# A change to a kernel

A Trainium2 kernel in raw Bass. Each change is traced through the code before it is run; then its result is given, and at the end why.

## The inputs

From the reference program:

~~~python
D_MODEL = 1024
BATCH = 1
SEQ = 1024
DEPTH = 1
HEAD_DIM = 64
FOX_HEADS = 8
DIL_GROUPS = ((128, 1), (512, 4), (2048, 16))
DIL_HEADS_PER_GROUP = 4
DIL_HEADS = DIL_HEADS_PER_GROUP * len(DIL_GROUPS)
D_FF = 4 * D_MODEL
ROPE_THETA = 500000.0
ROPE_DIM = HEAD_DIM // 4
Q_BLOCK = 128
EPS = 1e-6
NEG_INF = -1e30
FOX_W = FOX_HEADS * HEAD_DIM
DIL_W = DIL_HEADS * HEAD_DIM
DIL_OUT_W = DIL_HEADS_PER_GROUP * HEAD_DIM
IN_SPLIT_SIZES = (FOX_W, FOX_W, FOX_W, FOX_HEADS, DIL_W, DIL_W, DIL_W, D_MODEL, D_MODEL)
D_IN = sum(IN_SPLIT_SIZES)
kernel_name = 'hybrid_fox_dilated_gated_block'
_drawn_inputs = setup_inputs
def setup_inputs(seed: int = 0) -> dict:
    key = jax.random.key(seed)
    ks = jax.random.split(key, 12)
    f32 = jnp.float32
    def nrm(k, shape, fan_in):
        return jax.random.normal(k, shape, f32) * (fan_in ** -0.5)
    return {
        'x': jax.random.normal(ks[0], (BATCH, SEQ, D_MODEL), f32),
        'norm_attn_g': 1.0 + 0.02 * jax.random.normal(ks[1], (DEPTH, D_MODEL), f32),
        'w_in': nrm(ks[2], (DEPTH, D_MODEL, D_IN), D_MODEL),
        'b_forget': 2.0 + 0.5 * jax.random.normal(ks[3], (DEPTH, FOX_HEADS), f32),
        'w_branch_a': nrm(ks[4], (DEPTH, FOX_W, D_MODEL), FOX_W),
        'w_branch_b': nrm(ks[5], (DEPTH, DIL_OUT_W, D_MODEL), DIL_OUT_W),
        'w_out': nrm(ks[6], (DEPTH, D_MODEL, D_MODEL), D_MODEL),
        'norm_mlp_g': 1.0 + 0.02 * jax.random.normal(ks[7], (DEPTH, D_MODEL), f32),
        'w_up': nrm(ks[8], (DEPTH, D_MODEL, D_FF), D_MODEL),
        'w_down': nrm(ks[9], (DEPTH, D_FF, D_MODEL), D_FF),
        'norm_final_g': 1.0 + 0.02 * jax.random.normal(ks[10], (D_MODEL,), f32),
    }
def setup_inputs(seed=0):
    import zlib
    import numpy as np
    out = dict(_drawn_inputs(seed))
    spreads = {}
    factors = {'norm_attn_g': 6.822, 'norm_mlp_g': 8.932, 'norm_final_g': 8.483}
    for name, (base, spread) in spreads.items():
        noise = np.random.default_rng([zlib.crc32(name.encode()), seed]).standard_normal(out[name].shape)
        drawn = base * np.exp(spread * noise) if base else spread * noise
        out[name] = __import__('jax').numpy.asarray(drawn.astype(out[name].dtype))
    for name, factor in factors.items():
        out[name] = (out[name] * factor).astype(out[name].dtype)
    return out
~~~

## The kernel

This version passes the check below. Parts that the changes do not touch are left out, as marked.

~~~python
from contextlib import ExitStack
import concourse.bass as bass
from concourse import mybir
ALU = mybir.AluOpType
ACT = mybir.ActivationFunctionType
BF16 = mybir.dt.bfloat16
F32 = mybir.dt.float32
F32R = mybir.dt.float32r
AX_X = mybir.AxisListType.X
P = 128
D = 1024
S = 1024
KC = D // P
HD = 64
HALF = 512
EPS = 1e-6
BIG = 1e30
FOX_HEADS = 8
FOX_W = FOX_HEADS * HD
# ... lines 20 to 22 left out
COL_QB = COL_FA + FOX_HEADS
COL_KB = COL_QB + DIL_W
COL_VB = COL_KB + DIL_W
# ... lines 26 to 30 left out
N_DIL = 2 * len(DILATIONS)
# ... lines 32 to 37 left out
MIX = N_DIL + N_FOX
UP = 16
OUT_ORDER = (0, 4, 1, 5, 2, 6, 3, 7)
NB = UP + 32
P1, P2, P6, P5, P7, P4, P3 = range(7)
def block_products(n):
    if n == 0:
        return [(0, P1), (0, P2), (0, P6), (0, P5)]
    if n <= UP:
        order = [(n, P1), (n - 1, P7), (n - 2, P3), (n, P6), (n - 1, P4), (n, P2), (n, P5)]
        order += [(n - 1, P3)] if n == UP else []
    elif n == UP + 1:
        order = [(n, P1), (n - 1, P7), (n, P6), (n - 1, P4), (n, P2), (n, P5), (n - 1, P3)]
    else:
        order = [(n, P1), (n - 1, P7), (n - 1, P3), (n, P6), (n - 1, P4), (n, P2), (n, P5)]
    return [x for x in order if 0 <= x[0] < NB]
def form_of(n):
    return n if n < UP else UP + (n - UP) // 2
N_FORM = form_of(NB - 1) + 1
def last_use(u, j):
    return PRODUCT[u if u < UP else 2 * u - UP + 1, j]
PRODUCT = {x: i + 1 for i, x in enumerate(x for n in range(NB + 1) for x in block_products(n))}
A_FORMS = [(0, 0), (0, 1), (0, 2), (1, 0), (1, 1)]
for _n in range(1, UP):
    A_FORMS += [(_n + 1, 0), (_n, 2), (_n + 1, 1)]
A_FORMS += [(UP, 2)] + [(u, b) for u in range(UP + 1, N_FORM) for b in range(3)]
A_FORM = {x: i + 1 for i, x in enumerate(A_FORMS)}
H_FORMS = [(w, k) for k in range(3) for w in ("b11", "b21", "t2")]
# ... lines 66 to 71 stand in the diff
         if NB - 4 <= x[0] < NB]
# ... lines 73 to 80 stand in the diff
    c += 1 if pos else 0
    if c < 2 or c > 7:
        return []
    return [(c, j) for j in ((P3,), (P1, P6, P2), (P5,), (P7, P4))[pos]]
# ... lines 85 to 90 left out
def group_out(t, s):
    return next((g for g, steps in enumerate(group_steps(t)) if s - 1 in steps[-1:]), None)
# ... lines 93 to 136 left out
def build(nc, x, g_attn, w_in, b_forget, w_branch, w_out, g_mlp, w_up, w_down, g_final, rope, f_rows, x_mid, hidden, out):
# ... lines 138 to 144 left out
    with ExitStack() as ctx:
# ... lines 146 to 169 left out
        FORM_KB = (64, 80, 96, 0, 16, 32, 48)
# ... lines 171 to 173 left out
        f_acc = at("f_acc", [P, 1024], F32, FORM_KB[P6])
        f_g = at("f_g", [P, 1024], F32, FORM_KB[P6] + 4)
        y_tile = [at(f"y{i}", [P, 1024], F32, FORM_KB[(P2, P5, P7, P4)[i // 2]] + 4 * (i % 2))[:] for i in range(8)]
        ident = sb("ident", [P, P], F32)
# ... lines 178 to 180 left out
        mean_w = sb("mean_w", [P, P], F32)
# ... lines 182 to 188 left out
        xstat = sb("xstat", [P, KC], F32)
        xrstd = sb("xrstd", [P, KC], F32)
# ... lines 191 to 195 left out
        PS = [ctx.enter_context(nc.psum_tensor(f"ps{i}", [P, 1024], F32)) for i in range(4)]
# ... lines 197 to 229 left out
        kp = keep[:, :].rearrange("p (k c) -> p k c", k=KC)
# ... lines 231 to 235 left out
        def ps_bank(i):
            return PS[i // 2][:, (i % 2) * HALF:(i % 2 + 1) * HALF]
# ... lines 238 to 249 left out
        def a_part(n, j, part, k):
            b, i = form_place(j)
            cols = k * P if n < UP else k * 256 + n % 2 * P
# ... lines 253 to 287 left out
        gfin_in = sem("gfin_in")
# ... lines 289 to 381 left out
        c21_ok = sem("c21_ok")
# ... lines 383 to 400 left out
        fin12 = sem("fin12")
        fin22 = sem("fin22")
        fsq = sem("fsq")
        facc = sem("facc")
        fmean = sem("fmean")
        fmean_out = sem("fmean_out")
        froot = sem("froot")
        frstd = sem("frstd")
        ft_done = sem("ft_done")
        y_ok = sem("y_ok")
# ... lines 411 to 413 left out
        def _(sp):
# ... lines 415 to 432 left out
            for c in range(2, CH_OUT):
# ... lines 434 to 436 left out
                cols = ((COL_KB, COL_QB, COL_VB) if t < N_DIL else (FOX_W, 0, 2 * FOX_W) if t < MIX
# ... lines 438 to 466 left out
            def load_form(c, j):
                if c >= 2:
                    sp.wait_ge(done, PRODUCT[UP + 4 * c - 5, j])
                    sp.wait_ge(b_hi, D_FORM[c - 1, j])
                else:
                    sp.wait_ge(done, PRODUCT[UP - 1, P7 if j == P5 else j])
                    if c == 1:
                        sp.wait_ge(b_hi, D_FORM[0, j])
                if j in (P1, P3):
                    for i in range(2):
                        sp.wait_ge((u11_out if j == P1 else u22_out)[i], 16 * (c + 1))
                else:
                    sp.wait_ge({P2: u21_out, P6: t2_out, P5: t1_out, P7: t3_out, P4: t4_out}[j], 16 * (2 * c + 2))
                sp.dma_start(dn_raw[j][:, c % 2, 1, :, :],
                             hidden[2 * c:2 * c + 2, j].rearrange("k p c -> p k c")).then_inc(tile_in[j], 16)
            def store_u22(q):
                sp.wait_ge(u22_ok, q + 1)
                sp.dma_start(hidden[q, P3], u22[q % 2]).then_inc(u22_out[q % 2], 16)
            def store_t(q):
                sp.wait_ge(t_ok, 4 * q + 1)
                sp.dma_start(hidden[q, P7], t3).then_inc(t3_out, 16)
                sp.wait_ge(t_ok, 4 * q + 2)
                sp.dma_start(hidden[q, P6], t2).then_inc(t2_out, 16)
                sp.wait_ge(t_ok, 4 * q + 3)
                sp.dma_start(hidden[q, P5], u12).then_inc(t1_out, 16)
                sp.wait_ge(t_ok, 4 * q + 4)
                sp.dma_start(hidden[q, P4], t4).then_inc(t4_out, 16)
            def store_u21(q):
                sp.wait_ge(u21_ok, q + 1)
                sp.dma_start(hidden[q, P2], u21).then_inc(u21_out, 16)
            def store_u11(q):
                sp.wait_ge(u11_ok, q + 1)
                sp.dma_start(hidden[q, P1], u11[q % 2]).then_inc(u11_out[q % 2], 16)
            def reload(m):
                for i in range(2):
                    sp.wait_ge(x_out[i], 64)
                sp.dma_start(kp[:, m, :], x_mid[m]).then_inc(x_back[m], 16)
# ... lines 504 to 512 left out
            for n in range(KC):
# ... lines 514 to 525 left out
                if n >= 2:
                    sp.wait_ge(x_out[n % 2], 16 * (n // 2))
                sp.wait_ge(resid, n + 1)
                sp.dma_start(x_mid[OUT_ORDER[n]], kp[:, OUT_ORDER[n], :]).then_inc(x_out[n % 2], 16)
            for n in range(UP):
# ... lines 531 to 536 stand in the diff
                    sp.wait_ge(acc_ok, KC + 1)
                elif n == 1:
                    sp.wait_ge(mean_done, 1)
                else:
                    sp.wait_ge(a_lo, A_FORM[n, 2])
                load_a(q, "a21")
                if n == 1:
# ... lines 544 to 570 stand in the diff
            reload(1)
            load_form(0, P3)
            sp.wait_ge(r12_ok, UP)
            reload(3)
            def load_unit(u):
                sp.wait_ge(a_lo, A_FORM[u - 2, 2])
                load_a(u, "a21")
                load_a(u, "a22")
                sp.wait_ge(done, last_use(u - 2, P1))
# ... lines 580 to 592 stand in the diff
            sp.wait_ge(t1_out, 16 * UP)
            sp.wait_ge(t2_out, 16 * UP)
            reload(5)
            sp.wait_ge(u21_out, 16 * UP)
            sp.wait_ge(t4_out, 16 * UP)
            reload(7)
            for j in (P2, P5, P7, P4, P3):
                load_form(1, j)
            for n in range(UP + 3, NB):
                c, pos = divmod(n - UP, 4)
                if pos % 2 and form_of(n) + 2 < N_FORM:
                    load_unit(form_of(n) + 2)
                if pos == 0 and c < 7:
                    for j in D_ORDER:
                        load_form(c + 1, j)
# ... lines 608 to 615 stand in the diff
        def _(pool):
            n = [0]
            def step(ins):
                n[0] += 1
# ... lines 620 to 622 left out
            step(pool.memset(ident[:], 0.0))
# ... lines 624 to 626 left out
            step(pool.memset(mean_w[:], 1.0 / D))
            step(pool.memset(eps_c[:], EPS))
            step(pool.memset(spread_f[:], 0.0))
            settle()
            for m in (ident, ident_b):
# ... lines 632 to 650 left out
        def _(pe):
            def products_by_chunk(ps, w, mv, ready, n0):
                for k in range(KC):
                    pe.wait_ge(ready, n0 + k + 1)
                    for half in range(2):
                        cols = slice(half * HALF, (half + 1) * HALF)
                        for n, (wp, mp) in enumerate(((0, 0), (0, 1), (1, 0))):
                            ins = pe.matmul(ps[:, cols], w(wp, k), mv(mp, k)[:, cols], start=(k == 0 and n == 0),
                                            stop=(k == KC - 1 and n == 2), skip_group_check=True)
                return ins
            def split_products(ps, w, mv, ks):
                ins = None
                for half in range(2):
                    cols = slice(half * HALF, (half + 1) * HALF)
                    for k in range(ks):
                        for n, (wp, mp) in enumerate(((0, 0), (0, 1), (1, 0))):
                            ins = pe.matmul(ps[:, cols], w(wp, k), mv(mp, k)[:, cols],
                                            start=(k == 0 and n == 0), stop=(k == ks - 1 and n == 2))
                return ins
            def w_of(c):
                return lambda part, k: wsp[c % 2][:, part, k * P:(k + 1) * P]
            def h_at(part, k):
                return hspl[:, part, k, :]
            pe.wait_ge(consts, N_CONST)
            for half in range(2):
# ... lines 676 to 685 left out
                cols = slice(half * HALF, (half + 1) * HALF)
# ... lines 687 to 694 left out
            def project(u, g, a, b):
                c = CH0 + 3 * u + g // 2
                cols = slice((g % 2) * HALF, (g % 2 + 1) * HALF)
# ... lines 698 to 714 left out
            def scores(G):
                t, s = divmod(G, STEPS)
                h = s % 2
                tiles = tiles_of(G)
# ... lines 719 to 751 left out
            def out_transpose(i):
# ... lines 753 to 755 left out
                pe.transpose(ot_bank(i), o_nat[:, i % 2, :], ident[:]).then_inc(ot_done, 1)
            def values(G):
                t, s = divmod(G, STEPS)
                tiles = tiles_of(G)
# ... lines 760 to 778 left out
            def mixer_steps(first, last):
                for G in range(first, last + 4):
# ... lines 781 to 790 left out
                    late = G if first else G - 1
# ... lines 792 to 826 left out
            for n in range(6):
# ... lines 828 to 834 left out
                for half in range(2):
                    cols = slice(half * HALF, (half + 1) * HALF)
# ... lines 837 to 843 left out
            def branches(c):
                split_products(PS[2], w_of(c), lambda part, k: br_in[:, part, k, :], 4)
                split_products(PS[3], lambda part, k: wsp[c % 2][:, part, (4 + k) * P:(5 + k) * P],
                               lambda part, k: br_in[:, part, 4 + k, :], 2).then_inc(w_used, 1)
# ... lines 848 to 882 left out
            for n in range(KC):
# ... lines 884 to 894 left out
                else:
                    for k in range(KC):
                        for half in range(2):
                            cols = slice(half * HALF, (half + 1) * HALF)
# ... lines 899 to 906 left out
            def mean_square():
                pe.wait_ge(acc_ok, KC + 1)
                pe.wait_ge(xres, KC)
                for i in range(8):
                    ins = pe.matmul(PS[2][:, i:i + 1], tmp[:, 1, i * P:(i + 1) * P], mean_w[:, 0:1], start=True, stop=True)
                ins.then_inc(mean_done, 1)
            def spread_rstd():
                pe.wait_ge(rstd_ok, 1)
                for i in range(8):
                    ins = pe.matmul(PS[2][:, i * P:(i + 1) * P], xrstd[:, i:i + 1].broadcast_to((P, P)), ident[:],
                                    start=True, stop=True)
                ins.then_inc(rstd_done, 1)
            def b_block(n, j, part, k):
                if n >= UP:
                    return dn_b[j][:, (n - UP) // 4 % 2, part, k, :]
                if j in (P1, P2, P6):
                    return up_b[(P1, P2, P6).index(j)][:, part, k, :]
                return up_t13[k][:, part, j == P7, :] if j in (P5, P7) else up_t4b[:, j == P3, part, k, :]
            def product(n, j):
# ... lines 926 to 929 left out
                if j == P1:
                    if n < 2:
                        pe.wait_ge(resid, KC - 1)
                    else:
                        pe.wait_ge(c21_ok, n - 1)
                elif j == P2 and n < 2:
                    pe.wait_ge(xres, KC)
                elif j in (P2, P6):
                    pe.wait_ge(s1_ok, n + 1)
                elif j == P5:
# ... lines 940 to 945 left out
                elif j == P7:
                    pe.wait_ge(s2_ok, n + 1)
                elif j == P4:
# ... lines 949 to 957 left out
                first = j == P1 or j == P5 and n < UP + 4 or j == P2 and n < 2
                o = bank_b(n) if j == P2 else bank_c(n) if j == P5 else bank_e(n) if j == P3 else bank_a(n)
                ks = 2 if down else 4
                for k in range(ks):
                    if n == 0:
                        pe.wait_ge(hf_lo, H_FORM[{P1: "b11", P2: "b21", P6: "t2", P5: "t13", P7: "t13", P4: "t4b",
                                                  P3: "t4b"}[j], k])
                    for m, (wp, mp) in enumerate(((0, 0), (0, 1), (1, 0))):
# ... lines 966 to 968 left out
            for n in range(NB + 1):
                for q, j in block_products(n):
                    product(q, j)
                    if (q, j) == (0, P6):
# ... lines 973 to 988 stand in the diff
            chain = [0]
            def link(ins):
                chain[0] += 1
                ins.then_inc(achain, 1)
# ... lines 993 to 997 left out
            def square(i):
                act.wait_ge(tile_in[i], 16)
                after(act, x_sq, i)
                act.activation(PS[3][:], x_tile(i), ACT.Square, accum_out=xstat[:, i:i + 1]).then_inc(x_sq, 1)
            def root(half):
                act.wait_ge(x_st, half + 1)
                act.activation(xstat[:, 4 * half:4 * half + 4], xstat[:, 4 * half:4 * half + 4],
                               ACT.Sqrt).then_inc(x_root, 1)
# ... lines 1006 to 1119 left out
            def mixer_steps(first, last):
                for G in range(first, last + 5):
# ... lines 1122 to 1126 left out
                    late = G if first else G - 1
# ... lines 1128 to 1193 left out
            def gates(it, last):
                for n in range(6):
# ... lines 1196 to 1201 left out
                    if last and n == 5:
                        for k in range(KC - 1):
                            act.wait_ge(mixed_ok, k + 1 + PRIME)
                            act.copy(hspl[:, 0, k, :], kp[:, k, :]).then_inc(m_hi, 1)
# ... lines 1206 to 1212 left out
            act.copy(hspl[:, 0, KC - 1, :], kp[:, KC - 1, :]).then_inc(m_hi, 1)
            def scale(n):
# ... lines 1215 to 1221 left out
                act.activation(h_tile(m % 4, m // 4), kp[:, m, :], ACT.Copy, scale=gm_g[:, m:m + 1]).then_inc(h_scaled, 1)
            def square_mid(n):
# ... lines 1224 to 1227 left out
                act.activation(tmp[:, 0, :], kp[:, m, :], ACT.Square).then_inc(sq_ok, 1)
# ... lines 1229 to 1248 left out
            def form_hi(q, b):
# ... lines 1250 to 1253 left out
                if q >= 2:
                    act.wait_ge(done, last_use(q - 2, (P2, P5, P3)[b]))
# ... lines 1256 to 1259 left out
            def copy_s1(q):
                act.wait_ge(done, PRODUCT[q, P1])
# ... lines 1262 to 1268 left out
            def copy_s2(q):
                act.wait_ge(done, PRODUCT[q, P6])
# ... lines 1271 to 1279 left out
            def copy_s3(q):
                act.wait_ge(done, PRODUCT[q, P7])
# ... lines 1282 to 1293 left out
            def square_21(q):
                square_hidden(u21, c21_ok, q + 1, u21_ok)
            def square_11(q):
                square_hidden(u11[q % 2], r11_ok, q + 1, u11_ok)
            def dn_hi(c, j):
                act.wait_ge(tile_in[j], 16 * (c + 2))
                act.copy(dn_b[j][:, c % 2, 0, :, :], dn_raw[j][:, c % 2, 1, :, :]).then_inc(b_hi, 1)
            act.activation(warm_c[:], eps_c[:], ACT.Sqrt)
            for n in range(KC):
# ... lines 1303 to 1305 left out
                act.copy(kp[:, m, :], PS[2 + n % 2][:]).then_inc(xres, 1)
# ... lines 1307 to 1330 left out
            act.activation(xstat[:], xstat[:], ACT.Sqrt).then_inc(mean_root, 1)
# ... lines 1332 to 1335 left out
            act.copy(kp[:, 3, :], PS[2][:]).then_inc(rstd_out, 1)
            square_11(0)
            for n in range(1, UP):
                copy_s1(n)
# ... lines 1340 to 1345 stand in the diff
                    square_12(n - 2)
# ... lines 1347 to 1368 stand in the diff
            copy_s2(UP + 1)
            dn_hi(1, P1)
            form_hi(UP + 1, 2)
            def final_square(i):
                q, what = FINAL[i]
                act.wait_ge({"11": c11_ok, "12": fin12, "21": c21_ok, "22": fin22}[what],
                            {"11": q - UP + 3, "12": q - NB + 5, "21": q + 1, "22": q - NB + 5}[what])
                if i == 0:
                    act.wait_ge(done, PRODUCT[NB - 5, P1])
                after(act, facc, i - 3)
                act.activation(f_sq[:, i % 4, :], dn_out(q, what), ACT.Square).then_inc(fsq, 1)
            for n in range(UP + 2, NB):
# ... lines 1381 to 1396 stand in the diff
                    copy_s2(n)
                for i in final_events(n):
# ... lines 1399 to 1406 stand in the diff
                dve.sem_inc(primed, 1)
            chain = [0]
            def link(ins):
                chain[0] += 1
                ins.then_inc(dchain, 1)
                dve.wait_ge(dchain, chain[0])
            def split_lo(c, half=None):
                cols = slice(0, 1024) if half is None else slice(half * HALF, (half + 1) * HALF)
                dve.wait_ge(w_hi, c + 1)
                ins = dve.tensor_tensor(wsp[c % 2][:, 1, cols], raw[c % 2][:, cols],
                                        wsp[c % 2][:, 0, cols].bitcast(F32), ALU.subtract)
                if half != 0:
                    ins.then_inc(w_lo, 1)
            for half in range(2):
                h4 = slice(4 * half, 4 * half + 4)
                dve.wait_ge(x_sq, 4 * half + 4)
                dve.tensor_scalar(xstat[:, h4], xstat[:, h4], 1.0 / D, EPS, ALU.mult, ALU.add).then_inc(x_st, 1)
                dve.wait_ge(x_root, half + 1)
                dve.reciprocal(xrstd[:, h4], xstat[:, h4]).then_inc(x_rs, 1)
                dve.wait_ge(x_rs, half + 1)
                for i in range(4):
                    t = 4 * half + i
                    dve.tensor_scalar(x_tile(t), x_tile(t), xrstd[:, t:t + 1], None, ALU.mult).then_inc(x_scaled, 1)
# ... lines 1430 to 1433 left out
                for c in range(KC):
# ... lines 1435 to 1437 left out
                    cols = slice(half * HALF, (half + 1) * HALF)
                    dve.scalar_tensor_tensor(out=hspl[:, 1, c, cols], in0=bank, scalar=ga_g[:, c:c + 1],
                                             in1=hspl[:, 0, c, cols].bitcast(F32), op0=ALU.mult,
# ... lines 1441 to 1446 left out
            dve.tensor_scalar(fz, PS[2][0:H8, :], bfor[0:H8, :], None, ALU.add).then_inc(fz_ok, 1)
# ... lines 1448 to 1452 left out
            dve.tensor_tensor_scan(fc, fo, fz, 0.0, ALU.mult, ALU.add).then_inc(fcum_ok, 1)
            dve.wait_ge(consts, N_CONST)
            def rotate(u, which, half, n):
                cols = slice(half * HALF, (half + 1) * HALF)
                x = (k_raw, q_raw(u))[which][:, cols]
                other = v_raw[:, cols]
# ... lines 1459 to 1464 left out
                else:
                    dve.wait_ge(roped, 16 * u + 8 * which + 4 * half + n)
                    if n == 1:
                        ins = dve.tensor_tensor(x, x, rope_c[:, cols], ALU.mult)
                    elif n == 2:
                        ins = dve.tensor_tensor(other, other, rope_s[:, cols], ALU.mult)
                    else:
                        ins = dve.tensor_tensor(x, x, other, ALU.add)
# ... lines 1473 to 1478 left out
            def q_tile(G):
# ... lines 1480 to 1482 left out
                for dst in (0, 64):
                    dve.scalar_tensor_tensor(out=tile_view(q_st[dst:dst + 64, G % 3, 1, :], t),
                                             in0=tile_tokens(q_raw(t)[row:row + 64], t, s // 2), scalar=-QSCALE,
                                             in1=tile_view(q_st[row:row + 64, G % 3, 0, :].bitcast(F32), t),
                                             op0=ALU.mult, op1=ALU.subtract).then_inc(q_lo, 1)
# ... lines 1488 to 1511 left out
            def inverses(G):
                c = column(G)
                dve.wait_ge(exp_done, G + 1)
                dve.reciprocal(rowinv[:, c:c + 1], rowsum[:, c:c + 1]).then_inc(inv_done, 1)
            def outs(G):
# ... lines 1517 to 1521 left out
                dve.scalar_tensor_tensor(out=o_nat[:, i % 2, h * HD:(h + 1) * HD],
                                         in0=pso[:, h * P:h * P + HD], scalar=rowinv[:, c:c + 1],
                                         in1=o_part[:, h, :], op0=ALU.mult, op1=ALU.add).then_inc(on_done, 1)
# ... lines 1525 to 1595 left out
            for n in range(6):
# ... lines 1597 to 1600 left out
                dve.tensor_tensor(one, PS[pair][:], og[:, g, pair * 1024:(pair + 1) * 1024], ALU.mult).then_inc(spr_out, 1)
# ... lines 1602 to 1615 left out
            for n in range(2, 6):
                if n in (3, 5):
# ... lines 1618 to 1621 left out
                    for a in range(2):
                        dve.tensor_tensor(pair[a], pair[a], PS[2 + a][:], ALU.mult).then_inc(gmul, 1)
                    dve.wait_ge(gmul, 2 * m + 2 + PRIME)
                    dve.tensor_tensor(kp[:, m, :], pair[0], pair[1], ALU.add).then_inc(mixed_ok, 1)
                split_lo(C + n + 2)
            def mixed_lo(c):
                dve.wait_ge(m_hi, c + 1)
                dve.tensor_tensor(hspl[:, 1, c, :], kp[:, c, :], hspl[:, 0, c, :].bitcast(F32), ALU.subtract).then_inc(m_lo, 1)
            def gates(it, last):
                for n in range(6):
# ... lines 1632 to 1636 left out
                    if j == 2:
                        dve.wait_ge(w_used, it * 6 + (c + 1))
                        for a in range(2):
                            dve.wait_ge(sig_ok, it * 4 + (2 * m + a + 1) + PRIME)
                            dve.tensor_tensor(tmp[:, a, :], tmp[:, a, :], PS[2 + a][:], ALU.mult).then_inc(gmul, 1)
                        dve.wait_ge(gmul, it * 4 + (2 * m + 2) + PRIME)
                        a0 = it * 2048 + m * 1024
                        dve.tensor_tensor(keep[:, a0:a0 + 1024] if last else keep[:, bass.ds(a0, 1024)], tmp[:, 0, :], tmp[:, 1, :],
                                          ALU.add).then_inc(mixed_ok, 1)
# ... lines 1646 to 1652 left out
            def add(out, a, b, op=ALU.add):
                return dve.tensor_tensor(out, a, b, op)
            def sums(q, ops=(1, 2, 3, 4)):
                a = {x: a_block(q, x) for x in ("a11", "a12", "a21", "a22", "s1", "s2", "s3", "s4")}
                for i in ops:
                    if i == 1:
                        dve.wait_ge(a_in[q % 4], 64 * (q // 4 + 1))
                        if q >= 2:
                            dve.wait_ge(done, last_use(q - 2, P5))
# ... lines 1662 to 1687 left out
            def h_t2a(k):
                dve.wait_ge(h_scaled, 2 * k + 2)
                add(up_t2[:, 1, k, :], h_tile(k, 1)[:, right], h_tile(k, 0)[:, right], ALU.subtract).then_inc(h_sum, 1)
            def h_t2b(k):
                dve.wait_ge(h_sum, 5 * k + 1)
                add(up_t2[:, 1, k, :], up_t2[:, 1, k, :], h_tile(k, 0)[:, left]).then_inc(h_sum, 1)
            def h_t4(k):
                dve.wait_ge(hf_lo, H_FORM["b21", k])
                dve.wait_ge(h_sum, 5 * k + 2)
                add(h_tile(k, 1)[:, left], h_tile(k, 1)[:, left], up_t2[:, 1, k, :], ALU.subtract).then_inc(h_sum, 1)
            def h_t1(k):
# ... lines 1699 to 1701 left out
                add(t[:, left], t[:, right], t[:, left], ALU.subtract).then_inc(h_sum, 1)
            def h_t3(k):
                dve.wait_ge(h_sum, 5 * k + 4)
                t = h_tile(k, 0)
                add(t[:, right], h_tile(k, 1)[:, right], t[:, right], ALU.subtract).then_inc(h_sum, 1)
# ... lines 1707 to 1723 left out
            def add_square(n):
                dve.wait_ge(sq_ok, n + 1)
                dve.wait_ge(acc_ok, n + 1)
                add(tmp[:, 1, :], tmp[:, 1, :], tmp[:, 0, :]).then_inc(acc_ok, 1)
            def residual(n):
# ... lines 1729 to 1731 left out
                add(kp[:, m, :], kp[:, m, :], PS[n % 2][:]).then_inc(resid, 1)
# ... lines 1733 to 1768 left out
            dve.tensor_scalar(xstat[:], PS[2][:, 0:8], EPS, None, ALU.add).then_inc(mean_eps, 1)
            form_lo(1, 1)
            dve.wait_ge(mean_root, 1)
            dve.reciprocal(xrstd[:], xstat[:]).then_inc(rstd_ok, 1)
            for k in range(4):
                h_lo("t4b", k)
            def up_r11(q):
                dve.wait_ge(done, PRODUCT[q, P2])
# ... lines 1777 to 1783 left out
                if q < 2:
                    src = u11[q]
                    dve.wait_ge(s1_ok, q + 1)
                    add(src, bank_b(q), s1[q]).then_inc(c11_ok, 1)
                    dve.wait_ge(c11_ok, q + 1)
                dve.scalar_tensor_tensor(out=u11[q % 2], in0=src, scalar=0.0, in1=rstd_l,
                                         op0=ALU.max, op1=ALU.mult).then_inc(r11_ok, 1)
            def up_c22(q):
                dve.wait_ge(done, PRODUCT[q, P5])
# ... lines 1793 to 1796 left out
                add(u22[q % 2], bank_c(q), s3).then_inc(c22_ok, 1)
            def up_r22(q):
                dve.wait_ge(c22_ok, q + 1)
                dve.scalar_tensor_tensor(out=u22[q % 2], in0=u22[q % 2], scalar=0.0, in1=rstd_r,
                                         op0=ALU.max, op1=ALU.mult).then_inc(r22_ok, 1)
            def up_r21(q):
                dve.wait_ge(done, PRODUCT[q, P4])
# ... lines 1804 to 1808 left out
                dve.scalar_tensor_tensor(out=u21, in0=bank_a(q), scalar=0.0, in1=rstd_l,
                                         op0=ALU.max, op1=ALU.mult).then_inc(c21_ok, 1)
            def up_c12(q):
                dve.wait_ge(done, PRODUCT[q, P3])
                dve.wait_ge(s2_ok, q + 1)
                after(dve, t1_out, 16 * q)
                add(u12, bank_c(q), s2[q % 2]).then_inc(c12_ok, 1)
            def up_r12(q):
                dve.wait_ge(c12_ok, q + 1)
                dve.scalar_tensor_tensor(out=u12, in0=u12, scalar=0.0, in1=rstd_r,
                                         op0=ALU.max, op1=ALU.mult).then_inc(r12_ok, 1)
            def t_sums(q, ops=(1, 2, 3, 4)):
                for i in ops:
                    if i == 1:
                        dve.wait_ge(u22_ok, q + 1)
                        dve.wait_ge(u12_ok, q + 1)
                        after(dve, t3_out, 16 * q)
                        ins = add(t3, u22[q % 2], u12, ALU.subtract)
                    elif i == 2:
                        dve.wait_ge(u11_ok, q + 1)
                        after(dve, t2_out, 16 * q)
                        dve.wait_ge(t_ok, 4 * q + 1)
                        ins = add(t2, t3, u11[q % 2])
                    elif i == 3:
                        ins = add(u12, u12, u11[q % 2], ALU.subtract)
                    else:
                        dve.wait_ge(u21_ok, q + 1)
                        after(dve, t4_out, 16 * q)
                        dve.wait_ge(t_ok, 4 * q + 2)
                        ins = add(t4, u21, t2, ALU.subtract)
                    ins.then_inc(t_ok, 1)
            def dn_lo(c, j):
                dve.wait_ge(b_hi, D_FORM[c, j])
                add(dn_b[j][:, c % 2, 1, :, :], dn_raw[j][:, c % 2, 1, :, :], dn_b[j][:, c % 2, 0, :, :].bitcast(F32),
                    ALU.subtract).then_inc(b_lo, 1)
            def dn_add(n, what):
                j, bank, signal = {"11": (P2, bank_b, c11_ok), "12": (P3, bank_e, c12_ok), "21": (P4, bank_a, c21_ok),
                                   "22": (P7, bank_a, c22_ok)}[what]
# ... lines 1847 to 1850 left out
                add(o, o, bank(n)).then_inc(signal, 1)
            def dn_last(n, what):
                dve.wait_ge(done, PRODUCT[n, P5])
# ... lines 1854 to 1858 left out
                add(o, o, bank_c(n)).then_inc(fin12 if what == "12" else fin22, 1)
            def final_sum(i):
                half = int(FINAL[i][1][1]) - 1
                cols = (left, right)[half]
                dve.wait_ge(fsq, i + 1)
                if i == 0:
                    dve.wait_ge(gfin_in, 16)
                    link(dve.memset(f_acc[:], 0.0))
                else:
                    dve.wait_ge(facc, i)
                add(f_acc[:, cols], f_acc[:, cols], f_sq[:, i % 4, :]).then_inc(facc, 1)
            up_r11(0)
            for n in range(1, UP):
# ... lines 1872 to 1874 left out
                up_r22(n - 1)
                if n >= 2:
                    up_c12(n - 2)
                form_lo(n, 2)
# ... lines 1879 to 1902 stand in the diff
            dn_add(UP, "22")
            form_lo(UP + 1, 0)
            dn_add(UP, "21")
# ... lines 1906 to 1913 stand in the diff
            for n in range(UP + 2, NB + 1):
                forms = dn_forms(n)
# ... lines 1916 to 1925 stand in the diff
                    if more:
                        sums(u, (1,))
                    if n > UP + 2:
                        dn_add(n - 1, "22")
# ... lines 1930 to 1932 left out
                    if more:
                        sums(u, (3, 4))
                    dn_add(n - 1, "21")
                    for x in forms:
# ... lines 1937 to 1943 stand in the diff
                        form_lo(u, 0)
                    dn_add(n - 1, "12")
# ... lines 1946 to 1969 stand in the diff
    from concourse.bass_utils import run_bass_kernel_spmd
    f = {k: np.asarray(v) for k, v in inputs.items()}
    half = HD // 8
    inv = np.power(np.float32(500000.0), -np.arange(half, dtype=np.float32) * np.float32(2.0) / np.float32(2 * half))
# ... lines 1974 to 1976 left out
    for h in range(2):
        for part in range(2):
            rows = slice(h * HD + part * half, h * HD + (part + 1) * half)
            rope[rows, 0] = np.cos(ang)
            rope[rows, 1] = np.sin(ang) * (1.0 if part else -1.0)
# ... lines 1982 to 2004 left out
~~~

## The check

Each version is built for the chip and then run in the instruction-level simulator with its race detector on. The run must end, and the outputs must be finite and agree with the reference within bounds. A version can fail by a data race, a semaphore race, a deadlock, NaN or inf, wrong values, a read of memory that it has not written, or a refusal by the build. The simulator fills memory that was never written with NaN and refuses most reads of bytes that still belong to an earlier tile.

## Change 1, to the kernel above

~~~diff
--- before.py
+++ after.py
@@ -66,6 +66,7 @@
 H_FORMS += [("b11", 3), ("t13", 0), ("t13", 1), ("t13", 2), ("b21", 3), ("t2", 3), ("t13", 3), ("t4b", 0), ("t4b", 1),
             ("t4b", 2), ("t4b", 3)]
 H_FORM = {x: i + 1 for i, x in enumerate(H_FORMS)}
+Y_ORDER = (4, 5, 6, 7, 0, 1, 2, 3)
 D_ORDER = (P1, P6, P2, P5, P7, P4, P3)
 D_FORM = {(c, j): 7 * c + i + 1 for c in range(8) for i, j in enumerate(D_ORDER)}
 FINAL = [x for n in range(NB - 4, NB + 1) for x in ((n - 1, "22"), (n - 1, "12"), (n - 1, "21"), (n, "11"))
@@ -73,8 +74,7 @@
 def final_events(n):
     return [i for i, (q, what) in enumerate(FINAL) if n == (q if what == "11" else q + 1)]
 def dn_forms(n):
-    early = {UP - 1: [(0, P1)], UP: [(0, P6), (0, P2), (0, P5), (0, P7)], UP + 1: [(0, P4), (0, P3), (1, P1)],
-             UP + 2: [(1, P6)], UP + 3: [(1, P2), (1, P5), (1, P7)], UP + 4: [(1, P4), (1, P3)]}
+    early = {UP + 2: [(1, P6)], UP + 3: [(1, P2), (1, P5)], UP + 4: [(1, P7), (1, P4), (1, P3)]}
     if n in early:
         return early[n]
     c, pos = divmod(n - UP, 4)
@@ -531,6 +531,8 @@
                 q = n + 2
                 sp.wait_ge(done, PRODUCT[n, P1])
                 load_a(q, "a11")
+                if n == UP - 1:
+                    load_form(0, P1)
                 if n >= 1:
                     store_u22(n - 1)
                 if n == 0:
@@ -544,27 +546,27 @@
                     sp.wait_ge(hf_lo, H_FORM["t4b", 3])
                 load_a(q, "a22")
                 if n == UP - 1:
-                    load_form(0, P1)
+                    load_form(0, P6)
                 if n >= 2:
                     store_t(n - 2)
                 if n >= 1:
                     store_u21(n - 1)
                 if n == UP - 1:
-                    load_form(0, P6)
+                    load_form(1, P1)
+                    load_form(0, P2)
                 sp.wait_ge(done, PRODUCT[n, P2])
                 load_a(q, "a12")
-                if n == UP - 1:
-                    load_form(0, P2)
                 store_u11(n)
                 if n == 3:
                     reload(0)
-            store_u22(UP - 1)
+            load_form(1, P6)
             load_form(0, P5)
             load_form(0, P7)
+            store_u22(UP - 1)
             sp.wait_ge(c12_ok, UP - 1)
             reload(2)
+            load_form(0, P4)
             store_t(UP - 2)
-            load_form(0, P4)
             store_u21(UP - 1)
             sp.wait_ge(u11_out[0], 16 * (UP // 2))
             sp.wait_ge(u22_out[0], 16 * (UP // 2))
@@ -580,13 +582,11 @@
                 load_a(u, "a11")
                 sp.wait_ge(done, last_use(u - 2, P2))
                 load_a(u, "a12")
-            load_form(1, P1)
             load_unit(UP + 2)
             sp.wait_ge(t_ok, 4 * UP - 1)
             sp.wait_ge(u11_out[1], 16 * (UP // 2))
             reload(4)
             store_t(UP - 1)
-            load_form(1, P6)
             sp.wait_ge(t3_out, 16 * UP)
             sp.wait_ge(u22_out[1], 16 * (UP // 2))
             reload(6)
@@ -608,8 +608,8 @@
                 if n == NB - 4:
                     sp.wait_ge(done, PRODUCT[NB - 5, P6])
                     sp.dma_start(f_g[:], g_final).then_inc(gfin_in, 16)
-            for i in range(8):
-                sp.wait_ge(y_ok, i + 1)
+            for n, i in enumerate(Y_ORDER):
+                sp.wait_ge(y_ok, n + 1)
                 sp.dma_start(out_t[:, i, :], y_tile[i]).then_inc(y_out, 16)
             sp.wait_ge(y_out, 16 * 8)
         @block.gpsimd
@@ -973,16 +973,23 @@
                         mean_square()
                     if (q, j) == (1, P1):
                         spread_rstd()
-            pe.wait_ge(facc, 16)
-            for i in range(8):
-                ins = pe.matmul(PS[0][:, i:i + 1], f_acc[:, i * P:(i + 1) * P], mean_w[:, 0:1], start=True, stop=True)
-            ins.then_inc(fmean, 1)
-            for i in range(8):
-                if i >= 3:
-                    pe.wait_ge(y_ok, i - 2)
+            def final_mean(part):
+                pe.wait_ge(facc, 15 + part)
+                for i in (range(4, 8), range(4))[part]:
+                    ins = pe.matmul(ps_bank(4 + part)[:, i:i + 1], f_acc[:, i * P:(i + 1) * P], mean_w[:, 0:1],
+                                    start=True, stop=True)
+                ins.then_inc(fmean, 1)
+            pe.wait_ge(fin12, 4)
+            for n, i in enumerate(Y_ORDER):
+                if n == 2:
+                    pe.wait_ge(c21_ok, NB)
+                if n >= 3:
+                    pe.wait_ge(y_ok, n - 2)
                 for c in range(KC):
-                    ins = pe.transpose(PS[1 + i % 3][:, c * P:(c + 1) * P], kp[:, c, i * P:(i + 1) * P], ident[:])
+                    ins = pe.transpose(PS[(1, 3, 0)[n % 3]][:, c * P:(c + 1) * P], kp[:, c, i * P:(i + 1) * P], ident[:])
                 ins.then_inc(ft_done, 1)
+                if n < 2:
+                    final_mean(n)
         @block.scalar
         def _(act):
             act.sem_inc(sig_ok, 1)
@@ -1340,6 +1347,8 @@
                 form_hi(n + 1, 0)
                 copy_s3(n - 1)
                 square_22(n - 1)
+                if n == UP - 1:
+                    dn_hi(0, P1)
                 form_hi(n, 2)
                 copy_s2(n)
                 if n >= 2:
@@ -1347,22 +1356,21 @@
                 form_hi(n + 1, 1)
                 square_21(n - 1)
                 if n == UP - 1:
-                    dn_hi(0, P1)
+                    dn_hi(0, P6)
                 square_11(n)
             copy_s1(UP)
-            dn_hi(0, P6)
+            dn_hi(0, P2)
             copy_s3(UP - 1)
             square_22(UP - 1)
             square_12(UP - 2)
-            dn_hi(0, P2)
+            dn_hi(0, P5)
             copy_s2(UP)
-            dn_hi(0, P5)
+            dn_hi(0, P7)
+            square_21(UP - 1)
             form_hi(UP, 2)
-            square_21(UP - 1)
-            dn_hi(0, P7)
+            dn_hi(0, P4)
             copy_s1(UP + 1)
             square_12(UP - 1)
-            dn_hi(0, P4)
             form_hi(UP + 1, 0)
             dn_hi(0, P3)
             form_hi(UP + 1, 1)
@@ -1381,16 +1389,19 @@
                 forms = dn_forms(n)
                 copy_s1(n)
                 if n % 2:
-                    for x in forms[:2]:
+                    late = n == UP + 3
+                    for x in () if late else forms[:2]:
                         dn_hi(*x)
                     if form_of(n) + 1 < N_FORM:
                         form_hi(form_of(n) + 1, 0)
                         form_hi(form_of(n) + 1, 1)
-                    for x in forms[2:]:
+                    for x in () if late else forms[2:]:
                         dn_hi(*x)
                     copy_s2(n)
                     if form_of(n) + 1 < N_FORM:
                         form_hi(form_of(n) + 1, 2)
+                    for x in forms if late else ():
+                        dn_hi(*x)
                 else:
                     for x in forms:
                         dn_hi(*x)
@@ -1399,8 +1410,9 @@
                     final_square(i)
             for i in final_events(NB):
                 final_square(i)
-            act.wait_ge(fmean_out, 1)
-            act.activation(xstat[:], xstat[:], ACT.Sqrt).then_inc(froot, 1)
+            for part, cols in enumerate((slice(4, 8), slice(0, 4))):
+                act.wait_ge(fmean_out, part + 1)
+                act.activation(xstat[:, cols], xstat[:, cols], ACT.Sqrt).then_inc(froot, 1)
         @block.vector
         def _(dve):
             for primed in (gmul, mixed_ok):
@@ -1879,24 +1891,25 @@
                 if n >= 2:
                     up_r12(n - 2)
                     t_sums(n - 2)
+                if n == UP - 1:
+                    dn_lo(0, P1)
                 up_r21(n - 1)
                 form_lo(n + 1, 1)
-                if n == UP - 1:
-                    dn_lo(0, P1)
                 up_r11(n)
+            dn_lo(0, P6)
             sums(UP + 1)
-            dn_lo(0, P6)
+            dn_lo(0, P2)
             up_c22(UP - 1)
             up_r22(UP - 1)
             up_c12(UP - 2)
             up_r12(UP - 2)
-            dn_lo(0, P2)
+            t_sums(UP - 2, (1, 2))
             dn_lo(0, P5)
-            t_sums(UP - 2)
+            t_sums(UP - 2, (3, 4))
             up_r21(UP - 1)
+            dn_lo(0, P7)
             dn_add(UP, "11")
             form_lo(UP, 2)
-            dn_lo(0, P7)
             up_c12(UP - 1)
             up_r12(UP - 1)
             dn_lo(0, P4)
@@ -1906,8 +1919,8 @@
             dn_lo(0, P3)
             dn_add(UP + 1, "11")
             form_lo(UP + 1, 1)
+            t_sums(UP - 1, (1, 2))
             dn_add(UP, "12")
-            t_sums(UP - 1, (1, 2))
             dn_add(UP + 1, "22")
             t_sums(UP - 1, (3, 4))
             dn_lo(1, P1)
@@ -1916,10 +1929,15 @@
                 u = form_of(n) + 1
                 more = u < N_FORM and n > UP + 1
                 if n >= NB:
+                    ends = final_events(n - 1)
                     dn_add(n - 1, "22")
                     dn_last(n - 1, "22")
+                    for i in ends[:2]:
+                        final_sum(i)
                     dn_add(n - 1, "12")
                     dn_last(n - 1, "12")
+                    for i in ends[2:]:
+                        final_sum(i)
                     dn_add(n - 1, "21")
                 elif n % 2 == 0:
                     form_lo(u - 1, 2)
@@ -1937,7 +1955,8 @@
                         dn_lo(*x)
                     dn_add(n, "11")
                 else:
-                    for x in forms[:2]:
+                    late = n == UP + 3
+                    for x in () if late else forms[:2]:
                         dn_lo(*x)
                     dn_add(n - 1, "22")
                     if more:
@@ -1946,24 +1965,28 @@
                     if more:
                         form_lo(u, 1)
                     dn_add(n - 1, "21")
-                    for x in forms[2:]:
+                    for x in () if late else forms[2:]:
                         dn_lo(*x)
                     dn_add(n, "11")
+                    for x in forms if late else ():
+                        dn_lo(*x)
                 if NB > n > NB - 4:
                     dn_last(n - 1, "22")
                     dn_last(n - 1, "12")
-                for i in final_events(n):
+                for i in final_events(n) if n != NB - 1 else ():
                     final_sum(i)
-            dve.wait_ge(fmean, 1)
-            dve.tensor_scalar(xstat[:], PS[0][:, 0:8], EPS, None, ALU.add).then_inc(fmean_out, 1)
-            dve.wait_ge(froot, 1)
-            dve.reciprocal(xrstd[:], xstat[:]).then_inc(frstd, 1)
-            dve.wait_ge(frstd, 1)
-            dve.wait_ge(gfin_in, 16)
-            for i in range(8):
-                dve.wait_ge(ft_done, i + 1)
-                dve.scalar_tensor_tensor(out=y_tile[i], in0=PS[1 + i % 3][:], scalar=xrstd[:, i:i + 1],
-                                         in1=f_g[:], op0=ALU.mult, op1=ALU.mult).then_inc(y_ok, 1)
+            for part, tiles in enumerate(((4, 5), (6, 7, 0, 1, 2, 3))):
+                cols = (slice(4, 8), slice(0, 4))[part]
+                dve.wait_ge(fmean, part + 1)
+                dve.tensor_scalar(xstat[:, cols], ps_bank(4 + part)[:, cols], EPS, None, ALU.add).then_inc(fmean_out, 1)
+                dve.wait_ge(froot, part + 1)
+                dve.reciprocal(xrstd[:, cols], xstat[:, cols]).then_inc(frstd, 1)
+                dve.wait_ge(frstd, part + 1)
+                for i in tiles:
+                    n = Y_ORDER.index(i)
+                    dve.wait_ge(ft_done, n + 1)
+                    dve.scalar_tensor_tensor(out=y_tile[i], in0=PS[(1, 3, 0)[n % 3]][:], scalar=xrstd[:, i:i + 1],
+                                             in1=f_g[:], op0=ALU.mult, op1=ALU.mult).then_inc(y_ok, 1)
 def kernel(**inputs):
     import numpy as np
     import concourse.bacc as bacc
~~~

### Trace

1. Hunks in order.
   - `Y_ORDER = (4,5,6,7,0,1,2,3)` is added.
   - `dn_forms` loses its entries for UP-1 to UP+1, and (1,P7) moves from UP+3 to UP+4.
   - SP: `load_form(0,P1/P6/P2)` and `load_form(1,P1/P6)` come earlier. `store_u22(15)` moves behind `load_form(0,P7)`, and `load_form(0,P4)` goes ahead of `store_t(14)`.
   - SP: y stores follow `Y_ORDER`, counted by y_ok.
   - PE: the mean is split in two, into banks 4 and 5. Transposes start at fin12 and use PS[1], PS[3], PS[0].
   - ACT: `dn_hi` calls are moved, forms are late at n=19, and the root is split.
   - DVE: `dn_lo` and `t_sums` are moved, final sums of event 47 are deferred into n=48, and the y tail is split.

2. Does the b_hi/b_lo numbering still hold? D_FORM counts P1,P6,P2,P5,P7,P4,P3 for c=0, then c=1. ACT now issues (0,P1),(0,P6) in n=15, then (0,P2),(0,P5),(0,P7),(0,P4),(0,P3),(1,P1). Then come (1,P6) at 18, (1,P2),(1,P5) at 19, and (1,P7),(1,P4),(1,P3) at 20. DVE has the same sequence. Values 1 to 14 match.

3. Do the early loads overwrite live up-projection forms? `load_form(0,P1)` at n=15 follows `wait_ge(done, PRODUCT[n, P1])`, and the function waits for it again. P6 and P2 wait for PRODUCT[15,P6] and [15,P2]. P5 shares `up_t13` with P7 and waits for PRODUCT[15,P7], which lies in block 16, after (15,P5). `load_form(1,P1)` waits for done(15,P1), b_hi≥1 and both u11_out≥32, so rows 2 and 3 of `hidden` are stored. `load_form(1,P6)` waits for b_hi≥2 and t2_out≥64. The b_hi wait also keeps two loads on one tile_in semaphore from overlapping, which the DMA page's warning about shared semaphores requires.

4. Can the SP order at n=15 lock? SP: load_a(17,a11), load_form(0,P1), store_u22(14), a_lo wait, a21, a22, load_form(0,P6), store_t(13), store_u21(14), load_form(1,P1), load_form(0,P2), a12, store_u11(15). The P6 load holds back store_t(13) until (15,P6) ends. PE runs (15,P1),(14,P7),(13,P3),(15,P6). These need s2_ok 15 and s1_ok 16, from ACT before its `dn_hi(0,P6)`. DVE's `up_c12(13)` needs t1_out 208, which is stores through q=12, issued by SP at n=14. Nothing there needs store_t(13).

5. ACT at n=15: `dn_hi(0,P1)` precedes form_hi(15,2), while SP has its P1 load ahead of the a_lo wait on form (15,2). No cycle. `dn_hi(0,P6)` sits before square_11(15), and SP's P6 load sits before store_u11(15). `load_form(1,P1)` needs b_hi 1, already given. This ordering is consistent.

6. After the loop, ACT runs s1(16), dn_hi P2, s3(15), sq22(15), sq12(14), dn_hi P5, s2(16), dn_hi P7, sq21(15), form_hi(16,2), dn_hi P4, s1(17). SP runs (1,P6), (0,P5), (0,P7), store_u22(15), c12_ok 15, reload(2), (0,P4), store_t(14), store_u21(15).
   - The P5 and P7 loads need done(15,P7), available once s2_ok 16 and c21_ok 15 are in.
   - store_u22(15) needs sq22(15), ahead of dn_hi P5.
   - c12_ok 15 comes from DVE's up_c12(14), which needs t1_out 224 from store_t(13).
   - The P4 load needs done(15,P4), behind (16,P6), whose b_lo 2 DVE gives directly after the loop.

   Each edge points backward.

7. DVE there: `t_sums(14,(1,2))`, dn_lo P5, `t_sums(14,(3,4))`, up_r21(15), dn_lo P7. Op 4 still waits for t_ok 4q+2 and u21_ok 15. sq21(15) on ACT stands behind dn_hi P7, but dn_lo P7 needs only that dn_hi. up_c12(15) needs t1_out 240, whose store needs t_ok 59, already issued. `t_sums(15,(1,2))` before dn_add(16,"12") needs u12_ok 16, from up_r12(15) earlier on DVE and ACT's sq12(15) before form_hi(17,0). Nothing is left waiting.

8. n=19 late: (1,P2) and (1,P5) are first used by block 20, n=20 being the first of c=1. ACT's copy_s2(19) and DVE's dn_add(19,"11") need only products of 19 or less. (1,P7) is first used by (20,P7) in block 21, and ACT and DVE form it at n=20, DVE before dn_add(20,"11"). `load_form(2,j)` waits for D_FORM[1,j]. Order holds.

9. Final sums: FINAL has index 0 = (44,11), 1–4, 5–8, 9–12 = (46,22),(46,12),(46,21),(47,11), 13–15 = (47,22),(47,12),(47,21). At n=48 DVE runs sums 9,10 then 11,12 then 13,14,15, all sixteen in order. Square 12 waits for facc 9, given by n=46. Square 13 waits for facc 10, square 15 for 12. None waits for its own sum. f_sq's four slots stay guarded.

10. Is half of f_acc ready at facc 15? Sum 14 is (47,"12"), the last right-half one, and sum 15 is left. `final_mean(0)` reads tiles 4..7, columns 512..1023, and DVE's sum 15 writes only columns 0..511. The left mean waits for facc 16.

11. Could transposes read unfinished kp, or hit a busy bank? fin12≥4 follows dn_last(47,"22") on DVE, so the right half is final. dn_add(47,"21") may still run. It writes the left columns by final_sum's own halves, and tile 4 reads 512..639. It reads bank_a(47). Where is bank_a? Its definition is left out, but the first P1 products wait for `resid, KC - 1`, which frees PS[0] (n=6) and not PS[1] (n=7). That likely puts bank_a in PS[0], while tile 4 goes to PS[1]. The banks b, c and e were read by earlier DVE ops. ACT's copies precede P2/P3 through s1_ok and s2_ok.

12. Then `final_mean(0)` waits for facc 15, itself after dn_add(47,"21"), so bank 4 and later PS[3] are free. n=2 writes PS[0] after c21_ok 48 = 16+32. Reuse: n=3 in PS[1] waits for y_ok 1 (tile 4), n=4 in PS[3] for 2, n=5 in PS[0] for 3. DVE reads bank 4 columns 4:8 while PE writes bank 5: distinct banks, so the collision rule of the Trainium skill's PSUM page is kept.

13. Tail: fmean, fmean_out, froot and frstd each reach 1 then 2 with matching slices. DVE part 0 needs ft_done 1 and 2, neither depending on y_ok. y_tile uses slot 0 of P2,P5,P7,P4, last used by c=6 (n≤43), while c=7 is slot 1. The removed gfin_in wait is covered by final_sum(0) on the same queue. SP's y_ok n+1 matches Y_ORDER, which DVE follows.

14. Weighing: no fault met. The riskiest new access is the tile 4 transpose before dn_add(47,"21") ends, closed by `pe.wait_ge(fin12, 4)`, the right-half columns and PS[1] against PS[0]. Bank and alias definitions left out keep some doubt. The forecast is that the version will pass.

Verdict before the run: it passes the check (chance of passing: 87 in 100).

### Result

The version passed the check. It also gave the right result on a Trainium2 chip.

## Why change 1 passed

A near version deadlocked:

~~~text
DeadlockException: Deadlock detected!
simulate(): machine quiescent with 20 timeline(s) still parked — deadlock:
  Core 0: DVE waits for an instruction of its own.
  The program has branches, so an instruction said to be still to come may never run.
  Core 0: DVE is stuck at I-18891 (TensorScalarPtr, kernel.py:1821): t_ok (Sem237) is 58 and must be >= 60. DVE I-18892 (TensorTensor, kernel.py:1666) 
~~~

From that version to this one:

~~~diff
--- before.py
+++ after.py
@@ -1906,6 +1906,6 @@
             t_sums(UP - 2, (1, 2))
             dn_lo(0, P5)
+            t_sums(UP - 2, (3, 4))
             up_r21(UP - 1)
-            t_sums(UP - 2, (3, 4))
             dn_lo(0, P7)
             dn_add(UP, "11")
~~~

The easiest place to break is DVE's order around `u21`. In `t_sums`, op 4 is `add(t4, u21, t2, ALU.subtract)`, and `up_r21` writes `out=u21`, which has no `q % 2`: there is one buffer. So `t_sums(14)` op 4 must read `u21` before `up_r21(15)` overwrites it. After op 4, t_ok is 4·15 = 60. After ops 1 and 2 it is 4·14 + 2 = 58.

This version splits the sums around `dn_lo(0, P5)`, but keeps `t_sums(UP - 2, (3, 4))` ahead of `up_r21(UP - 1)`, so t_ok reaches 60 first.

The near version swaps these two lines. Its message says DVE is stuck at a TensorScalarPtr because t_ok "is 58 and must be >= 60", and that DVE waits for an instruction of its own. The instruction is likely the `scalar_tensor_tensor` of `up_r21(15)`. The TensorTensor I-18892 is likely op 3, next on the same queue. The two missing increments stand behind the wait, and no other engine makes them.

The rule is that an in-order queue must not wait for an increment placed later on itself. The message shows the wait on t_ok, whose line in `up_r21` is left out; the buffer reuse that calls for it is in the code, and the vector queue's strict FIFO order is in the skill pages.

The trace in hindsight. The forecast was right. Step 7 came nearest: it walks the DVE order with `t_sums(14,(3,4))` before `up_r21(15)` and the waits of op 4. It does not name the reverse need, that `up_r21(15)` may overwrite the single `u21` only at t_ok 60, and so leaves the deciding order unexplained. 

Steps 11 and 13 rest in part on left-out lines: the banks behind `bank_a` and the others, and the slot layout under `y_tile`. The run reports no race or wrong value for either, which settles them for this version in the simulator. The separate chip run gave the right result.

To carry over. When sums are split or moved on one in-order queue around the next write of a single-buffered tile, check that every reader whose count that write waits for still stands before it. Here that is `t_sums(14)` through t_ok 60 ahead of `up_r21(15)`.
